# A change to a kernel

A Trainium2 kernel in Tile. Each change is traced through the code before it is run; then its result is given, and at the end why.

## The inputs

From the reference program:

~~~python
D_MODEL = 1024
BATCH = 1
SEQ = 1024
DEPTH = 1
PLE_DIM = 256
POOL_GROUPS = 4
POOL_WIDTH = D_MODEL // 2
POOL_GROUP_DIM = POOL_WIDTH // POOL_GROUPS
POOL_WINDOWS = (2, 4, 8, 16)
MAX_WINDOW = 16
LRU_WIDTH = D_MODEL
LRU_HEADS = 8
LRU_HEAD_DIM = LRU_WIDTH // LRU_HEADS
CONV_WIDTH = 4
LRU_C = 8.0
N_BRANCHES = 2
D_FF = ((8 * D_MODEL // 3 + 255) // 256) * 256
RMS_EPS = 1e-6
IN_COLS = POOL_WIDTH + 2 * LRU_WIDTH + N_BRANCHES * D_MODEL
kernel_name = "hybrid_pool_rglru_gated_block"
_drawn_inputs = setup_inputs
def setup_inputs(seed: int = 0) -> dict:
    key = jax.random.key(seed)
    ks = jax.random.split(key, 32)
    f32 = jnp.float32
    nrm = lambda k, shape, fan_in: jax.random.normal(k, shape, f32) * (fan_in ** -0.5)
    gain = lambda k, shape: 1.0 + 0.02 * jax.random.normal(k, shape, f32)
    small = lambda k, shape: 0.02 * jax.random.normal(k, shape, f32)
    u = jax.random.uniform(ks[14], (DEPTH, LRU_WIDTH), f32, 0.9, 0.999)
    s = u ** (1.0 / LRU_C)
    lru_lambda = jnp.log(s) - jnp.log1p(-s)
    return {
        "x": jax.random.normal(ks[0], (BATCH, SEQ, D_MODEL), f32),
        "p": jax.random.normal(ks[1], (DEPTH, BATCH, SEQ, PLE_DIM), f32),
        "norm1_g": gain(ks[2], (DEPTH, D_MODEL)),
        "w_in": nrm(ks[3], (DEPTH, D_MODEL, IN_COLS), D_MODEL),
        "b_gate": small(ks[4], (DEPTH, N_BRANCHES, D_MODEL)),
        "pool_w": nrm(ks[5], (DEPTH, POOL_GROUPS, POOL_GROUP_DIM, POOL_GROUP_DIM), POOL_GROUP_DIM),
        "pool_scale": 1.0 + 0.1 * jax.random.normal(ks[6], (DEPTH, POOL_WIDTH), f32),
        "pool_proj": nrm(ks[7], (DEPTH, POOL_WIDTH, D_MODEL), POOL_WIDTH),
        "conv_w": nrm(ks[8], (DEPTH, CONV_WIDTH, LRU_WIDTH), CONV_WIDTH),
        "conv_b": small(ks[9], (DEPTH, LRU_WIDTH)),
        "w_rg": nrm(ks[10], (DEPTH, LRU_HEADS, LRU_HEAD_DIM, LRU_HEAD_DIM), LRU_HEAD_DIM),
        "b_rg": small(ks[11], (DEPTH, LRU_HEADS, LRU_HEAD_DIM)),
        "w_ig": nrm(ks[12], (DEPTH, LRU_HEADS, LRU_HEAD_DIM, LRU_HEAD_DIM), LRU_HEAD_DIM),
        "b_ig": small(ks[13], (DEPTH, LRU_HEADS, LRU_HEAD_DIM)),
        "lru_lambda": lru_lambda,
        "lru_proj": nrm(ks[15], (DEPTH, LRU_WIDTH, D_MODEL), LRU_WIDTH),
        "w_out": nrm(ks[16], (DEPTH, D_MODEL, D_MODEL), D_MODEL),
        "norm2_g": gain(ks[17], (DEPTH, D_MODEL)),
        "w_ffn_in": nrm(ks[18], (DEPTH, D_MODEL, 2 * D_FF), D_MODEL),
        "w_ffn_out": nrm(ks[19], (DEPTH, D_FF, D_MODEL), D_FF),
        "ple_norm_g": gain(ks[20], (DEPTH, D_MODEL)),
        "w_ple_gate": nrm(ks[21], (DEPTH, D_MODEL, D_MODEL), D_MODEL),
        "w_ple_proj": nrm(ks[22], (DEPTH, PLE_DIM, D_MODEL), PLE_DIM),
        "final_g": gain(ks[23], (D_MODEL,)),
    }
def setup_inputs(seed=0):
    import zlib
    import numpy as np
    out = dict(_drawn_inputs(seed))
    spreads = {}
    factors = {'norm1_g': 5.045,
     'b_gate': 8.0,
     'b_rg': 8.0,
     'b_ig': 8.0,
     'norm2_g': 4.582,
     'ple_norm_g': 8.0,
     'final_g': 2.904}
    for name, (base, spread) in spreads.items():
        noise = np.random.default_rng([zlib.crc32(name.encode()), seed]).standard_normal(out[name].shape)
        drawn = base * np.exp(spread * noise) if base else spread * noise
        out[name] = __import__('jax').numpy.asarray(drawn.astype(out[name].dtype))
    for name, factor in factors.items():
        out[name] = (out[name] * factor).astype(out[name].dtype)
    return out
~~~

## The kernel

This version passes the check below.

~~~python
from collections import deque
from contextlib import ExitStack
import concourse.bass as bass
import concourse.tile as tile
from concourse import mybir
from concourse._compat import with_exitstack
F32 = mybir.dt.float32
BF16 = mybir.dt.bfloat16
F32R = mybir.dt.float32r
AF = mybir.ActivationFunctionType
ALU = mybir.AluOpType
ET = mybir.EngineType
P = 128
D = 1024
T = 1024
H = 512
KD = D // P
DFF = 2816
NJ = DFF // P
PLE = 256
KP = PLE // P
NG = 4
NH = 8
EPS = 1e-6
LRU_C = 8.0
NA = 51
NWARM = 10
NFIRST = 4
NHOLD = 4
CHUNKS = ((0, 3), (3, 7), (7, 11))
AHEAD = 3
LOADS = 2
RATE = 0.5
C_G1, C_BG, C_PS, C_CW, C_CB, C_BR, C_BI, C_LAM, C_G2, C_G3, C_GF = (
    0, 8, 24, 28, 60, 68, 76, 84, 92, 100, 108)
NCONST = 116
PRODUCT = {1: ("A11", "B11", "A"), 2: ("A12", "B21", "B"), 3: ("S4", "B22", "C"),
           4: ("A22", "T4", "A"), 5: ("S1", "T1", "C"), 6: ("S2", "T2", "A"), 7: ("S3", "T3", "A")}
class Unit:
    def __init__(self, wops, emit, post=None, pre=None, us=2.7):
        self.wops, self.emit, self.post, self.pre, self.us = wops, emit, post, pre, us
        self.ahead, self.loads = AHEAD, LOADS
        self.early = None
@with_exitstack
def hybrid_block(ctx: ExitStack, tc: tile.TileContext, xT, pT, vec, w_in, w_rgig, w_pool,
                 w_pproj, w_lru, w_out, w_fin, w_fout, w_pg, w_pp, outT):
    nc = tc.nc
    act, dve, pool, pe = nc.scalar, nc.vector, nc.gpsimd, nc.tensor
    cp = ctx.enter_context(tc.tile_pool(name="cp", bufs=1))
    ap_ = ctx.enter_context(tc.tile_pool(name="ap", bufs=1))
    dp = ctx.enter_context(tc.tile_pool(name="dp", bufs=1, space=bass.MemoryType.DRAM))
    pp = ctx.enter_context(tc.tile_pool(name="pp", bufs=8, space=bass.MemoryType.PSUM))
    ctx.enter_context(tc.manual_schedule(engines={ET.PE, ET.SP, ET.DVE, ET.Activation, ET.Pool}))
    def at(name, dt=F32):
        return ap_.tile([P, T], dt, name=name, tag="a", bufs=NA)
    def ps():
        return pp.tile([P, H], F32, name="ps", tag="ps")
    def spill(name):
        return dp.tile([P, T], F32, name=name, tag=name)
    LOW, HIGH = slice(0, H), slice(H, T)
    def store(out, x):
        pool.dma_start(out, x)
    warm = cp.tile([P, H], BF16, name="warm")
    dve.memset(warm, 1.0)
    wps = ps()
    for _ in range(NWARM):
        pe.matmul(wps, warm[:, :P], warm, start=True, stop=True)
    cv = cp.tile([P, NCONST], F32, name="cv")
    mean = cp.tile([P, 1], F32, name="mean")
    pool.memset(mean, 1.0 / D)
    ident = cp.tile([P, P], F32, name="ident")
    pool.memset(ident, 1.0)
    pool.affine_select(ident, ident, pattern=[[-1, P]], compare_op=ALU.is_equal, fill=0.0, base=0,
                       channel_multiplier=1)
    icnt = cp.tile([P, 16], F32, name="icnt")
    for t in range(16):
        pool.memset(icnt[:, t:t + 1], 1.0 / (t + 1))
    def col(base, i):
        return cv[:, base + i:base + i + 1]
    def hi(op, x):
        act.copy(op[:, :x.shape[1]], x)
    def lo(op, x):
        n = x.shape[1]
        dve.tensor_tensor(op[:, H:H + n], x, op[:, :n].bitcast(F32), ALU.subtract)
    def split(x, name):
        ops = at(name, F32R), at(name, F32R)
        for op, s in zip(ops, (LOW, HIGH)):
            hi(op, x[:, s])
        for op, s in zip(ops, (LOW, HIGH)):
            lo(op, x[:, s])
        return ops
    def split_scaled(x, scale, name):
        ops = at(name, F32R), at(name, F32R)
        for op, s in zip(ops, (LOW, HIGH)):
            act.activation(op[:, :H], x[:, s], AF.Copy, scale=scale)
        for op, s in zip(ops, (LOW, HIGH)):
            dve.scalar_tensor_tensor(op[:, H:], x[:, s], scale, op[:, :H].bitcast(F32), ALU.mult,
                                     ALU.subtract)
        return ops
    class Raw:
        def __init__(self, src):
            self.src, self.tile = src, None
        def load(self):
            if self.tile is None:
                n = self.src.shape[-1]
                self.tile = at("wr")
                nc.sync.dma_start(self.tile[:, :n], self.src)
    class Direct:
        def __init__(self, raw, a, b):
            self.raw, self.a, self.b = raw, a, b
        def load(self):
            self.raw.load()
        def first(self):
            self.x = self.raw.tile[:, self.a:self.b]
            self.op = at("w", F32R)
            hi(self.op, self.x)
        def second(self):
            lo(self.op, self.x)
            del self.x
    class PairOf:
        def __init__(self, src1, src2, shared, j):
            self.r1, self.r2 = Raw(src1), Raw(src2)
            self.shared, self.j = shared, j
            self.n = src1.shape[-1] // 2
        def place(self, name):
            n = self.n
            if name == "S2":
                t = self.shared[self.j // 2]
                return t[:, :n] if self.j % 2 == 0 else t[:, H:H + n]
            r, right = {"A11": (self.r1, 0), "S3": (self.r1, 0), "A12": (self.r1, 1), "S4": (self.r1, 1),
                        "A21": (self.r2, 0), "S1": (self.r2, 0), "A22": (self.r2, 1)}[name]
            return r.tile[:, right * n:(right + 1) * n]
        def operand(self, name):
            if name == "S2" and self.j // 2 not in self.shared:
                self.shared[self.j // 2] = at("s2")
            for f, out, a, b in {"S1": ((dve.tensor_sub, "S3", "A11", "A21"),
                                        (dve.tensor_add, "S1", "A21", "A22")),
                                 "S2": ((dve.tensor_sub, "S2", "A22", "S3"),),
                                 "S4": ((dve.tensor_sub, "S4", "A12", "S2"),)}.get(name, ()):
                f(self.place(out), self.place(a), self.place(b))
            return at("w", F32R), self.place(name)
    class Sum:
        def __init__(self, pair, name):
            self.pair, self.name = pair, name
        def load(self):
            if self.name in ("A11", "A12"):
                self.pair.r1.load()
            else:
                self.pair.r2.load()
        def first(self):
            self.op, self.x = self.pair.operand(self.name)
            hi(self.op, self.x)
        def second(self):
            lo(self.op, self.x)
            del self.x
    def mm3(bank, wop, c, xop, first, last, more=False):
        a, b = wop[:, c * P:(c + 1) * P], wop[:, H + c * P:H + (c + 1) * P]
        pe.matmul(bank, a, xop[:, :H], start=first, stop=False, skip_group_check=more)
        pe.matmul(bank, a, xop[:, H:], start=False, stop=False, skip_group_check=more)
        pe.matmul(bank, b, xop[:, :H], start=False, stop=last, skip_group_check=more)
    def mm6(banks, wop, c, xops, first, last):
        a, b = wop[:, c * P:(c + 1) * P], wop[:, H + c * P:H + (c + 1) * P]
        for w, s, f, e in ((a, LOW, first, False), (a, HIGH, False, False), (b, LOW, False, last)):
            for bank, xop in zip(banks, xops):
                pe.matmul(bank, w, xop[:, s], start=f, stop=e)
    background = deque()
    have = set()
    credit = [0.0]
    def step(g):
        try:
            return next(g)
        except StopIteration:
            background.remove(g)
            return 0.0
    def run_background(us):
        credit[0] = min(credit[0] + us, 3.0)
        waiting = []
        while credit[0] > 0:
            g = next((g for g in list(background)[:2] if g not in waiting), None)
            if g is None:
                return
            cost = step(g)
            if cost is None:
                waiting.append(g)
            else:
                credit[0] -= cost
                if g in background and len(background) > 1 and background[0] is g:
                    background[0], background[1] = background[1], background[0]
    def force(*keys):
        while any(k not in have for k in keys):
            assert background or inserted, keys
            for g in list(background)[:2]:
                step(g)
            while inserted:
                u = inserted.popleft()
                u.emit()
                u.post()
    def finish(g):
        for _ in g:
            pass
    units = []
    inserted = deque()
    def drive():
        wseq, place = [], {}
        for u in units:
            for w in u.wops:
                if id(w) not in place:
                    place[id(w)] = len(wseq)
                    wseq.append(w)
        loaded = made = done = 0
        at_w = -1
        before = None
        def after():
            if before is not None and before.post is not None:
                before.post()
        for u in units:
            while inserted:
                after()
                before = inserted.popleft()
                before.emit()
            after()
            before = u
            if u.early is not None:
                u.early()
            for w in u.wops:
                at_w = max(at_w, place[id(w)])
            last = min(at_w + u.ahead, len(wseq) - 1)
            while loaded < len(wseq) and loaded <= last + 1 + u.loads:
                wseq[loaded].load()
                loaded += 1
            while done < made and done <= last:
                wseq[done].second()
                done += 1
            while made < len(wseq) and made <= last + 1:
                wseq[made].first()
                made += 1
            while done <= at_w:
                wseq[done].second()
                done += 1
            if u.pre is not None:
                u.pre()
            run_background(u.us * RATE)
            u.emit()
        after()
    def add_square(x, ss, first):
        if first:
            act.activation(ss, x, AF.Square)
        else:
            sq = at("sq")
            act.activation(sq, x, AF.Square)
            dve.tensor_add(ss, ss, sq)
    class Rstd:
        def __init__(self, ss, t0=0, t1=T):
            self.ss, self.t0, self.t1, self.n = ss, t0, t1, (t1 - t0) // P
        def sums(self, last=None):
            n = self.n
            m = ps()
            for i in range(n):
                t = self.t0 + i * P
                pe.matmul(m[:, i:i + 1], self.ss[:, t:t + P], mean, start=True, stop=last is None)
                if last is not None:
                    pe.matmul(m[:, i:i + 1], last[:, i * P:(i + 1) * P], mean, start=False, stop=True)
            sm = cp.tile([P, 3, 8], F32, name="sm", tag="sm", bufs=3)
            v, r, t = (sm[:, i, :n] for i in range(3))
            dve.tensor_scalar(v, m[:, :n], EPS, None, ALU.add)
            act.activation(t, v, AF.Sqrt)
            dve.reciprocal(r, t)
            dve.tensor_mul(t, r, r)
            dve.tensor_mul(t, t, v)
            dve.tensor_scalar(t, t, -0.5, 1.5, ALU.mult, ALU.add)
            dve.tensor_mul(r, r, t)
            self.v, self.r = v, r
        def spread(self, r=None, keep=True):
            r = self.r if r is None else r
            rep = at("rstd") if keep else None
            for b in range(0, self.n, 4):
                bank = ps()
                n = min(4, self.n - b)
                for i in range(n):
                    pe.matmul(bank[:, i * P:(i + 1) * P],
                              r[:, b + i:b + i + 1].broadcast_to([P, P]), ident, start=True, stop=True)
                if not keep:
                    return bank
                act.copy(rep[:, self.t0 + b * P:self.t0 + (b + n) * P], bank[:, :n * P])
            return rep
    class Acts:
        def __init__(self, nk=4):
            self.op, self.a, self.b, self.done, self.nk = {}, {}, {}, set(), nk
            self.steps = [(n, k, s) for n in ORDER for k, s in
                          [(0, 0)] + [p for k in range(1, nk) for p in ((k, 0), (k - 1, 1))] + [(nk - 1, 1)]]
        def source(self, name, k):
            t = (self.b if name in ("B21", "B22") else self.a)[k]
            return t[:, HIGH if name in ("B22", "T3") else LOW]
        def run(self, name, k, second):
            if (name, k, second) in self.done:
                return
            self.done.add((name, k, second))
            x = self.source(name, k)
            if second:
                lo(self.op[name, k], x)
                return
            a = self.a[k]
            if name == "T1":
                dve.tensor_sub(x, a[:, HIGH], x)
            elif name == "T2":
                b = self.b[k]
                dve.tensor_sub(x, b[:, HIGH], x)
                dve.tensor_sub(a[:, HIGH], b[:, HIGH], a[:, HIGH])
            elif name == "T4":
                dve.tensor_sub(x, self.b[k][:, LOW], x)
            self.op[name, k] = at("x" + name, F32R)
            hi(self.op[name, k], x)
        def make(self, name, part=1.0):
            mine = [s for s in self.steps if s[0] == name]
            for s in mine[:-int(-len(mine) * part // 1)]:
                self.run(*s)
    ORDER = ("B11", "T1", "T2", "B21", "T3", "B22", "T4")
    QS = (1, 5, 6, 2, 7, 3, 4)
    def strassen(acts, pairs, out_of, pre=None, nk=4, last=None, groups=None):
        ws = []
        banks = {}
        outs = {}
        n = len(pairs)
        groups = groups or [3] + [2] * ((n - 6) // 2) + [3]
        for size in groups:
            shared = {}
            ws += [PairOf(*p, shared, j) for j, p in enumerate(pairs[len(ws):len(ws) + size])]
        def unit(i, q, where, j, size):
            wname, xname, bname = PRODUCT[q]
            w = Sum(ws[i], wname)
            def emit():
                if (i, bname) not in banks:
                    banks[i, bname] = ps()
                bank = banks[i, bname]
                first = q in (1, 2, 5)
                for k in range(nk):
                    mm3(bank, w.op, k, acts.op[xname, k], first and k == 0, k == nk - 1,
                        not first)
            def post():
                if i not in outs:
                    outs[i] = out_of(i)
                outs[i](q, banks[i, bname])
            u = Unit([w], emit, post, us=0.68 * nk)
            if pre is not None and where == 0:
                u.pre = lambda: pre(q, j, size)
            elif last is not None and where == len(groups) - 1:
                u.pre = lambda: last(q, j, size)
            return u
        i = 0
        for where, size in enumerate(groups):
            units.extend(unit(i + j, q, where, j, size) for q in QS for j in range(size))
            i += size
    def some_operands(acts, k, names):
        for name in names:
            if name == "T2":
                acts.run("T1", k, 0)
                acts.run("T1", k, 1)
            acts.run(name, k, 0)
            yield {"T1": 0.7, "T2": 1.4, "T4": 0.7}.get(name, 0.1)
            yield None
            acts.run(name, k, 1)
            yield 0.7
    def prepare(acts):
        def pre(q, j, size):
            at_q = QS.index(q)
            if j == 0:
                acts.make(ORDER[at_q])
            if at_q + 1 < len(ORDER):
                acts.make(ORDER[at_q + 1], part=(j + 1) / size)
        return pre
    class Plain:
        def __init__(self, then1, then2):
            self.then = then1, then2
            self.z, self.left = None, {2, 3}
        def __call__(self, q, bank):
            if self.z is None:
                self.z = at("z"), at("z")
            self.left.discard(q)
            z1, z2 = self.z
            if q == 1:
                act.copy(z1[:, LOW], bank)
            elif q == 2:
                dve.tensor_add(z1[:, LOW], z1[:, LOW], bank)
            elif q == 6:
                act.copy(z1[:, HIGH], bank)
            elif q == 3:
                dve.tensor_add(z1[:, HIGH], z1[:, HIGH], bank)
            elif q == 5:
                act.copy(z2[:, HIGH], bank)
            elif q == 7:
                dve.tensor_add(z2[:, HIGH], z2[:, HIGH], bank)
            else:
                act.copy(z2[:, LOW], bank)
                self.then[1](z2)
            if q in (2, 3) and not self.left:
                self.then[0](z1)
    ps_raw = [at("pr") for _ in range(KP)]
    xk = [at("x") for _ in range(KD)]
    wpp_ops = [Direct(Raw(w_pp[m]), 0, PLE) for m in range(KD)]
    act.dma_start(cv, vec)
    for k in range(KD):
        nc.sync.dma_start(xk[k], xT[k])
    for k in range(KP):
        nc.sync.dma_start(ps_raw[k], pT[k])
        wpp_ops[k].load()
    for k in range(KP, KD):
        wpp_ops[k].load()
    ss1 = at("ss")
    for k in range(KD):
        add_square(xk[k], ss1, k == 0)
    pops = [(at("p", F32R), at("p", F32R)) for _ in ps_raw]
    for k in range(KP):
        for i in (0, 1):
            for f in (hi, lo):
                f(pops[k][i], ps_raw[k][:, (LOW, HIGH)[i]])
        wpp_ops[k].first()
        wpp_ops[k].second()
    for w in wpp_ops[KP:]:
        w.first()
        w.second()
    e_spill = [spill(f"e{m}") for m in range(KD)]
    norm1 = Rstd(ss1)
    state = {}
    def ple_unit(m):
        banks = []
        w = wpp_ops[m]
        def emit():
            if m == 0:
                norm1.sums()
            banks.extend((ps(), ps()))
            for k in range(KP):
                if k == 1 and m == 2:
                    state["rstd1"] = norm1.spread()
                for bank, xop in zip(banks, pops[k]):
                    mm3(bank, w.op, k, xop, k == 0, k == KP - 1)
        def post():
            e = at("e")
            act.copy(e[:, LOW], banks[0])
            act.copy(e[:, HIGH], banks[1])
            store(e_spill[m], e)
        u = Unit([], emit, post)
        if m < 2:
            u.ahead, u.loads = -2, 6
        else:
            u.ahead = min(2 * m - 4, AHEAD)
        return u
    beside = [ple_unit(m) for m in range(NFIRST, KD)]
    for m in range(NFIRST):
        units.append(ple_unit(m))
    xa = Acts()
    def normed(x, g):
        dve.scalar_tensor_tensor(x, x, g, state["rstd1"], ALU.mult, ALU.mult)
    prepare_x = prepare(xa)
    def pre_z(q, j, size):
        if q == 1 and j:
            for k in (2 * j - 2, 2 * j - 1):
                normed(xk[4 + k], col(C_G1, 4 + k))
                xa.b[k] = xk[4 + k]
        prepare_x(q, j, size)
        if q == 4:
            have.add("xa")
    sc = cp.tile([P, 8, NH], F32, name="sc")
    e_, d_, s_, s2, acc, mx, nsp, psp = (sc[:, i, :] for i in range(8))
    def softplus():
        while "xa" not in have:
            yield None
        lam = cv[:, C_LAM:C_LAM + NH]
        act.activation(e_, lam, AF.Abs)
        act.activation(e_, e_, AF.Exp, scale=-1.0)
        pool.tensor_scalar(d_, e_, 2.0, None, ALU.add)
        yield None
        dve.reciprocal(d_, d_)
        pool.tensor_mul(s_, e_, d_)
        pool.tensor_mul(s2, s_, s_)
        pool.tensor_scalar(acc, s2, 1.0 / 17, 1.0 / 15, ALU.mult, ALU.add)
        for q in (13, 11, 9, 7, 5, 3, 1):
            pool.tensor_mul(acc, acc, s2)
            pool.tensor_scalar(acc, acc, 1.0 / q, None, ALU.add)
        pool.tensor_mul(acc, acc, s_)
        pool.tensor_scalar(mx, lam, -1.0, 0.0, ALU.mult, ALU.max)
        pool.tensor_add(acc, acc, acc)
        pool.tensor_add(acc, acc, mx)
        pool.tensor_scalar(nsp, acc, -LRU_C, None, ALU.mult)
        pool.tensor_scalar(psp, acc, LRU_C, None, ALU.mult)
        yield 0.4
    def kept_operands(a, b, out, k, key):
        acts = Acts(1)
        acts.a[0], acts.b[0] = a, b
        for name in ORDER:
            acts.run(name, 0, 0)
            yield {"T1": 0.7, "T2": 1.4, "T4": 0.7}.get(name, 0.1)
            yield None
            acts.run(name, 0, 1)
            store(out[name, k], acts.op.pop((name, 0)).bitcast(F32))
            yield 0.7
        have.add((key, k))
    class Loaded:
        def __init__(self, src, key, k0, n, order, begin, step):
            self.src, self.key, self.k0, self.op = src, key, k0, {}
            self.order, self.begin, self.step, self.units = order, begin, step, 0
        def load_some(self, every=False):
            n = len(self.order) if every else int((self.units - self.begin) / self.step) + 1
            self.units += 1
            for name, k in self.order[len(self.op):max(n, 0)]:
                force((self.key, self.k0 + k))
                self.op[name, k] = at("l" + name, F32R)
                nc.sync.dma_start(self.op[name, k].bitcast(F32), self.src[name, self.k0 + k])
    gl_spill = [spill(f"gl{c}") for c in range(NH)]
    y_spill = [spill(f"y{c}") for c in range(NH)]
    g_spill = [spill(f"g{i}") for i in range(16)]
    m_spill = [spill(f"mx{i}") for i in range(NG)]
    def chain(c, z):
        while "xa" not in have:
            yield None
        if c % 2:
            for _ in range(5):
                yield None
        xc = at("xc")
        act.activation(xc, z, AF.Identity, scale=col(C_CW, 3 * NH + c), bias=col(C_CB, c))
        yield None
        for j in (2, 1, 0):
            d = 3 - j
            dve.scalar_tensor_tensor(xc[:, d:], z[:, :T - d], col(C_CW, j * NH + c), xc[:, d:],
                                     ALU.mult, ALU.add)
            if j == 2:
                wr = at("wrg")[:, :2 * P]
                nc.sync.dma_start(wr, w_rgig[c])
            yield 1.3
        w = at("wrgo", F32R)
        xo = {0: at("xc0", F32R)}
        hi(w, wr)
        hi(xo[0], xc[:, LOW])
        yield None
        lo(w, wr)
        lo(xo[0], xc[:, LOW])
        yield 1.1
        r, ig = at("r"), at("ig")
        def half(h):
            banks = []
            def emit():
                banks.extend((ps(), ps()))
                for i in (0, 1):
                    mm3(banks[i], w, i, xo[h], True, True)
            def post():
                s = (LOW, HIGH)[h]
                act.activation(r[:, s], banks[0], AF.Sigmoid, bias=col(C_BR, c))
                act.activation(ig[:, s], banks[1], AF.Sigmoid, bias=col(C_BI, c))
                have.add(("rg", c, h))
            return Unit([], emit, post)
        yield None
        inserted.append(half(0))
        xo[1] = at("xc1", F32R)
        hi(xo[1], xc[:, HIGH])
        yield None
        lo(xo[1], xc[:, HIGH])
        yield 0.7
        yield None
        inserted.append(half(1))
        while ("rg", c, 1) not in have:
            yield None
        th, q = at("th"), at("q")
        act.activation(th, r, AF.Tanh, scale=psp[:, c:c + 1])
        act.activation(r, r, AF.Exp, scale=nsp[:, c:c + 1])
        act.activation(q, r, AF.Square)
        dve.tensor_mul(ig, ig, xc)
        yield 1.2
        yield None
        dve.scalar_tensor_tensor(th, q, 1.0, th, ALU.add, ALU.mult)
        dve.tensor_scalar(th, th, 0.0, None, ALU.max)
        yield 1.9
        act.activation(th, th, AF.Sqrt)
        pool.memset(th[:, 0:1], 1.0)
        while ("gl", c) not in have:
            yield None
        gl = at("gl")
        nc.sync.dma_start(gl, gl_spill[c])
        yield None
        dve.tensor_mul(ig, ig, th)
        yield 1.2
        dve.tensor_tensor_scan(ig, r, ig, 0.0, ALU.mult, ALU.add)
        yield 2.3
        dve.tensor_mul(ig, ig, gl)
        yield 1.2
        store(y_spill[c], ig)
        have.add(("y", c))
    wpo = {}
    def pooling(gi, z):
        while "xa" not in have:
            yield None
        w = 2 << gi
        cur = z
        for i in range(gi + 1):
            d = 1 << i
            nxt = at("ws")
            pool.tensor_copy(nxt[:, :d], cur[:, :d])
            dve.tensor_add(nxt[:, d:], cur[:, d:], cur[:, :T - d])
            cur = nxt
            yield 1.3
        wr = at("wrp")[:, :P]
        nc.sync.dma_start(wr, w_pool[:, gi * P:(gi + 1) * P])
        dve.tensor_mul(cur[:, :w], cur[:, :w], icnt[:, :w])
        dve.tensor_sub(cur[:, :w], cur[:, :w], z[:, :w])
        dve.scalar_tensor_tensor(cur[:, w:], cur[:, w:], 1.0 / w, z[:, w:], ALU.mult, ALU.subtract)
        yield 1.6
        wo = at("wpo", F32R)
        xo = {0: at("pl0", F32R)}
        hi(wo, wr)
        hi(xo[0], cur[:, LOW])
        yield None
        lo(wo, wr)
        lo(xo[0], cur[:, LOW])
        yield 0.9
        mx_ = at("mx")
        def half(h):
            bank = []
            def emit():
                bank.append(ps())
                mm3(bank[0], wo, 0, xo[h], True, True)
            def post():
                act.activation(mx_[:, (LOW, HIGH)[h]], bank[0], AF.Copy, scale=col(C_PS, gi))
                if h == 1:
                    store(m_spill[gi], mx_)
                    have.add(("mx", gi))
            return Unit([], emit, post)
        yield None
        inserted.append(half(0))
        xo[1] = at("pl1", F32R)
        hi(xo[1], cur[:, HIGH])
        yield None
        lo(xo[1], cur[:, HIGH])
        yield 0.7
        yield None
        inserted.append(half(1))
        yield 0.1
    ZP, ZL, ZG, ZS = 0, 4, 12, 20
    def then(i):
        def lru(z):
            background.append(chain(i - ZL, z))
            if i == ZL + NH - 1:
                background.append(begin_mixed())
        def pool_(z):
            background.append(pooling(i, z))
        def gelu(z):
            act.activation(z, z, AF.Gelu_apprx_tanh)
            store(gl_spill[i - ZG], z)
            have.add(("gl", i - ZG))
        def gate(z):
            act.activation(z, z, AF.Sigmoid, bias=col(C_BG, i - ZS))
            store(g_spill[i - ZS], z)
        return gate if i >= ZS else gelu if i >= ZG else lru if i >= ZL else pool_
    zs = []
    rest = [(ZS + i, ZS + i + 1) for i in range(0, 16, 2)]
    rest[1:1] = [(ZP, ZP + 1)]
    rest[3:3] = [(ZP + 2, ZP + 3)]
    for c in range(0, NH, 2):
        zs += [(ZL + c, ZL + c + 1), (ZG + c, ZG + c + 1)] + rest[:2]
        rest = rest[2:]
    zs += rest
    background.append(softplus())
    def last_z(q, j, size):
        if q == 6:
            have.add("free")
    strassen(xa, [(w_in[a], w_in[b]) for a, b in zs],
             lambda i: Plain(then(zs[i][0]), then(zs[i][1])), pre_z, last=last_z)
    def early():
        for k in range(4):
            normed(xk[k], col(C_G1, k))
            xa.a[k] = xk[k]
            xa.run("B11", k, 0)
            if k:
                xa.run("B11", k - 1, 1)
        xa.run("B11", 3, 1)
    units[NFIRST].early = early
    for i, u in enumerate(beside):
        units.insert(NFIRST + 1 + 2 * i, u)
    def plain(srcs, nk, xs_of, done, pre=None, side=1, order=None):
        order = order or range(nk)
        mine = {}
        for m, src in enumerate(srcs):
            raws = Raw(src)
            banks = {}
            parts = [(a, min(a + 4, nk)) for a in range(0, nk, 4)]
            for a, b in parts:
                w = Direct(raws, a * P, b * P)
                def emit(m=m, w=w, a=a, b=b, banks=banks):
                    if a == 0:
                        banks[m] = ps(), ps()
                    xs = xs_of()
                    for k in order[a:b]:
                        mm6(banks[m], w.op, k % 4, xs[k], k == order[0], k == order[-1])
                def post(m=m, b=b, banks=banks):
                    if b == nk:
                        done(m, banks[m])
                def before(m=m, a=a):
                    if pre is not None:
                        pre(m, a)
                mine[m, a] = Unit([w], emit, post, before, us=1.36 * (b - a))
        seq = [(m, a) for a, b in parts for m in range(side)]
        seq += [(m, a) for m in range(side, len(srcs)) for a, b in parts]
        units.extend(mine[i] for i in seq)
    mixed, ys = {}, {}
    t0 = {}
    gate_of = {}
    def load_gate(i):
        gate_of[i] = at("g")
        nc.sync.dma_start(gate_of[i], g_spill[i])
    def reload(src, into, key, name):
        x = at(name)
        nc.sync.dma_start(x, src)
        yield None
        yield None
        ops = into[key] = at(name, F32R), at(name, F32R)
        hi(ops[0], x[:, LOW])
        hi(ops[1], x[:, HIGH])
        yield None
        lo(ops[0], x[:, LOW])
        lo(ops[1], x[:, HIGH])
        have.add((name, "op", key))
        yield 1.4
    def begin_mixed():
        while "free" not in have or any(("mx", g) not in have for g in range(NG)):
            yield None
        for gi in range(NG):
            background.append(reload(m_spill[gi], mixed, gi, "mx"))
        load_gate(0)
    def pre_pproj(m, a):
        if m == 0:
            force(*[("y", c) for c in range(NH)], *[("mx", "op", g) for g in range(NG)])
            for c in range(NH):
                background.append(reload(y_spill[c], ys, c, "y"))
        if m + 1 < KD:
            load_gate(m + 1)
    def done_pproj(m, banks):
        g = gate_of.pop(m)
        for b, s in zip(banks, (LOW, HIGH)):
            dve.tensor_mul(g[:, s], g[:, s], b)
        t0[m] = g
    plain([w_pproj[m] for m in range(KD)], NG, lambda: mixed, done_pproj, pre_pproj)
    ms = {}
    def pre_lru(m, a):
        if m == 0 and a == 0:
            force(*[("y", "op", c) for c in range(4)])
            load_gate(8)
        if m == 0 and a == 4:
            force(*[("y", "op", c) for c in range(4, NH)])
        if a == 0 and m + 1 < KD:
            load_gate(8 + m + 1)
    def done_lru(m, banks):
        g = gate_of.pop(8 + m)
        for b, s in zip(banks, (LOW, HIGH)):
            dve.tensor_mul(g[:, s], g[:, s], b)
        dve.tensor_add(g, g, t0.pop(m))
        ms[m] = split(g, "m")
    plain([w_lru[m] for m in range(KD)], KD, lambda: ys, done_lru, pre_lru, 2)
    h_spill = [spill(f"h{m}") for m in range(KD)]
    va = Acts()
    xr = {}
    def load_xr(m):
        xr[m] = at("xr")
        nc.sync.dma_start(xr[m], xT[m])
    def pre_out(m, a):
        if a == 0:
            if m == 0:
                state["ss2"] = at("ss")
                state["rep1"] = norm1.spread()
                load_xr(0)
            if m + 1 < KD:
                load_xr(m + 1)
    def residual(m):
        def then(z):
            h = xr.pop(m)
            for b, s in zip(z, (LOW, HIGH)):
                dve.tensor_add(h[:, s], h[:, s], b)
            store(h_spill[m], h)
            v = at("v")
            dve.scalar_tensor_tensor(v, h, col(C_G2, m), state["rep1"], ALU.mult, ALU.mult)
            if m % 2 == 0:
                va.a[m // 2] = v
                background.append(some_operands(va, m // 2, ("B11", "T1")))
            else:
                va.b[m // 2] = v
                background.append(some_operands(va, m // 2, ("T2",)))
            add_square(h, state["ss2"], m == 0)
            if m == KD - 1:
                state["norm2"] = Rstd(state["ss2"])
        return then
    plain([w_out[m] for m in range(KD)], KD, lambda: ms, lambda m, banks: residual(m)(banks), pre_out, 2)
    f_spill = [spill(f"f{j}") for j in range(NJ)]
    prepare_v = prepare(va)
    def pre_fin(q, j, size):
        prepare_v(q, j, size)
        if q == 5 and j == 0:
            state["norm2"].sums()
            n2 = state["norm2"]
            ratio = cp.tile([P, 8], F32, name="ratio")
            dve.reciprocal(ratio, norm1.r)
            dve.tensor_mul(ratio, ratio, n2.r)
            state["ratio"] = ratio
        if q == 7 and j == 0:
            state["rep2"] = state["norm2"].spread(state["ratio"])
        if q == 4:
            have.add("va")
    class Gated:
        def __init__(self, j):
            self.j, self.g, self.u, self.left = j, None, None, 7
        def __call__(self, q, bank):
            if self.g is None:
                self.g, self.u = at("fg"), at("fu")
            g, u = self.g, self.u
            if q == 1:
                act.copy(g[:, LOW], bank)
            elif q == 2:
                dve.tensor_add(g[:, LOW], g[:, LOW], bank)
            elif q == 6:
                act.copy(g[:, HIGH], bank)
            elif q == 3:
                dve.tensor_add(g[:, HIGH], g[:, HIGH], bank)
            elif q == 5:
                act.copy(u[:, HIGH], bank)
            elif q == 7:
                dve.tensor_add(u[:, HIGH], u[:, HIGH], bank)
            else:
                dve.tensor_mul(u[:, LOW], bank, state["rep2"][:, LOW])
            self.left -= 1
            if not self.left:
                background.append(self.last())
        def last(self):
            while "va" not in have:
                yield None
            rep, g, u = state["rep2"], self.g, self.u
            dve.tensor_mul(g, g, rep)
            act.activation(g, g, AF.Silu)
            dve.tensor_mul(u[:, HIGH], u[:, HIGH], rep[:, HIGH])
            yield 1.9
            yield None
            dve.tensor_mul(u, u, g)
            f_tile[self.j] = u
            yield 1.2
            if self.j % 2:
                k = self.j // 2
                background.append(kept_operands(f_tile.pop(2 * k), f_tile.pop(2 * k + 1), f_spill, k, "f"))
    f_tile = {}
    f_spill = {(n, k): dp.tile([P, T], F32, name=f"f{n}_{k}", tag=f"f{n}_{k}")
               for n in ORDER for k in range(NJ // 2)}
    hs, v2 = {}, {}
    class Residual:
        def __init__(self, c, i):
            self.c, self.i, self.left = c, i, [4, 3]
            if c == 0:
                for m in (2 * i, 2 * i + 1):
                    hs[m] = at("h")
            elif c == 1:
                self.h = at("hr"), at("hr")
                for m, h in zip((2 * i, 2 * i + 1), self.h):
                    nc.sync.dma_start(h, h_spill[m])
        def __call__(self, q, bank):
            h = hs[2 * self.i], hs[2 * self.i + 1]
            for t, s in {1: ((0, LOW),), 2: ((0, LOW),), 6: ((0, HIGH),), 3: ((0, HIGH),),
                         5: ((1, HIGH),), 7: ((1, HIGH),), 4: ((1, LOW),)}[q]:
                if self.c == 0 and q in (1, 5, 6, 4):
                    act.copy(h[t][:, s], bank)
                else:
                    dve.tensor_add(h[t][:, s], h[t][:, s], bank)
                self.left[t] -= 1
                if not self.left[t] and self.c == 1:
                    dve.tensor_add(h[t], h[t], self.h[t])
                if not self.left[t] and self.c == len(CHUNKS) - 1:
                    complete.append(2 * self.i + t)
                    if "room" in have:
                        some_v2()
    complete = deque()
    def some_v2():
        while complete:
            done_fout(complete.popleft())
    def done_fout(m):
        if "ss3" not in state:
            state["ss3"] = at("ss")
            first = True
        else:
            first = False
        v2[m] = split_scaled(hs[m], col(C_G3, m), "v2")
        add_square(hs[m], state["ss3"], first)
    chunks = [Loaded(f_spill, "f", k0, k1 - k0, [(n, k) for n in ORDER for k in range(k1 - k0)],
                     4 if k0 == 0 else 3, 1.1 if k0 == 0 else 0.8) for k0, k1 in CHUNKS]
    def next_chunk(c):
        def last(q, j, size):
            if c < len(CHUNKS):
                chunks[c].load_some()
                return
            if q == QS[3]:
                have.add("room")
            if "room" in have and complete:
                done_fout(complete.popleft())
        return last
    strassen(va, [(w_fin[j], w_fin[NJ + j]) for j in range(NJ)], Gated, pre_fin,
             last=next_chunk(0))
    for c, (k0, k1) in enumerate(CHUNKS):
        def pre_fout(q, j, size, c=c):
            chunks[c].load_some()
        strassen(chunks[c], [(w_fout[2 * i, :, k0 * 2 * P:k1 * 2 * P],
                              w_fout[2 * i + 1, :, k0 * 2 * P:k1 * 2 * P]) for i in range(KD // 2)],
                 lambda i, c=c: Residual(c, i), pre_fout, k1 - k0, next_chunk(c + 1), [2, 2])
    def run_all():
        while background:
            for g in list(background)[:2]:
                step(g)
    es = {}
    def load_e(m):
        es[m] = at("e")
        nc.sync.dma_start(es[m], e_spill[m])
    def ple_gate(m, s, bank, ss, last=False):
        hm = hs[m][:, s]
        g = state["gp"] = at("pg")
        g = g[:, :H]
        dve.tensor_mul(g, bank, state["rstd3"][:, s])
        act.activation(g, g, AF.Sigmoid)
        some()
        dve.tensor_mul(g, g, es[m][:, s])
        dve.tensor_add(hm, hm, g)
        if m == 0:
            act.activation(ss[:, s], hm, AF.Square)
        else:
            sq = at("sq")[:, :H]
            act.activation(sq, hm, AF.Square)
            some()
            if last:
                return sq
            dve.tensor_add(ss[:, s], ss[:, s], sq)
    def put_out(rstd4, m, s):
        hm = hs[m][:, s]
        dve.scalar_tensor_tensor(hm, hm, col(C_GF, m), rstd4, ALU.mult, ALU.mult)
        nc.sync.dma_start(outT[m, :, s], hm)
    todo = deque()
    def some():
        if todo:
            put_out(*todo.popleft())
    def pre_pg(m, a):
        if m == 0 and a == 0:
            run_all()
            state["ss4"] = at("ss4")
            load_e(0)
            load_e(1)
        elif a == 0 and m + 1 < KD:
            load_e(m + 1)
        if m == 0 and a == 4:
            state["norm3"] = Rstd(state["ss3"])
            state["norm3"].sums()
    def done_pg(m, banks):
        if "rstd3" not in state:
            state["rstd3"] = state["norm3"].spread()
        for b, s in zip(banks, (LOW, HIGH)):
            ple_gate(m, s, b, state["ss4"])
    plain([w_pg[m] for m in range(KD - NHOLD)], KD, lambda: v2, done_pg, pre_pg, 3,
          (0, 1, 2, 3, 4, 6, 5, 7))
    tails = {}
    for m in range(KD - NHOLD, KD):
        r = Raw(w_pg[m])
        tails[m] = Direct(r, 0, H), Direct(r, H, T)
    halves = {}
    for p, s in enumerate((LOW, HIGH)):
        for m in range(KD - NHOLD, KD):
            bank = []
            def emit(p=p, m=m, bank=bank):
                bank.append(ps())
                for k in range(KD):
                    if p == 1 and m == KD - NHOLD and k == 5:
                        halves[0] = Rstd(state["ss4"], 0, H)
                        halves[0].sums()
                    mm3(bank[0], tails[m][k // 4].op, k % 4, v2[k][p], k == 0, k == KD - 1)
                if p == 1 and m == KD - NHOLD:
                    rep = halves[0].spread(keep=False)
                    todo.extend((rep, i, LOW) for i in range(KD))
            def post(p=p, m=m, s=s, bank=bank):
                end = p == 1 and m == KD - 1
                sq = ple_gate(m, s, bank[0], state["ss4"], end)
                if not end:
                    some()
                    return
                while todo:
                    some()
                n4 = Rstd(state["ss4"], H, T)
                n4.sums(sq)
                rep = n4.spread(keep=False)
                for i in range(KD):
                    put_out(rep, i, HIGH)
            def pre(p=p, m=m):
                if p == 0 and m + 1 < KD:
                    load_e(m + 1)
            units.append(Unit(list(tails[m]), emit, post, pre, us=5.4))
    drive()
def kernel(**inputs):
    import numpy as np
    import concourse.bacc as bacc
    from concourse.bass_utils import run_bass_kernel_spmd
    a = {k: np.asarray(v) for k, v in inputs.items()}
    def cols(v):
        return v.reshape(-1, P).T
    def tiles(w):
        k, m = w.shape
        return np.ascontiguousarray(
            w.reshape(k // P, P, m // P, P).transpose(2, 1, 0, 3)).reshape(m // P, P, k)
    vec = np.concatenate([
        cols(a["norm1_g"][0]), cols(a["b_gate"][0].reshape(-1)), cols(a["pool_scale"][0]),
        cols(a["conv_w"][0].reshape(-1)), cols(a["conv_b"][0]), cols(a["b_rg"][0].reshape(-1)),
        cols(a["b_ig"][0].reshape(-1)), cols(a["lru_lambda"][0]), cols(a["norm2_g"][0]),
        cols(a["ple_norm_g"][0]), cols(a["final_g"])], axis=1)
    def pairs(w):
        return w.reshape(KD // 2, 2, P, -1).transpose(1, 0, 2, 3).reshape(D, -1)
    blocks = [2 * k + i for k0, k1 in CHUNKS for i in (0, 1) for k in range(k0, k1)]
    arrays = {
        "xT": a["x"][0].T.reshape(KD, P, T),
        "pT": a["p"][0, 0].T.reshape(KP, P, T),
        "vec": vec,
        "w_in": tiles(a["w_in"][0]),
        "w_rgig": np.concatenate([a["w_rg"][0], a["w_ig"][0]], axis=2),
        "w_pool": a["pool_w"][0].transpose(1, 0, 2).reshape(P, NG * P),
        "w_pproj": tiles(a["pool_proj"][0]),
        "w_lru": tiles(a["lru_proj"][0]),
        "w_out": tiles(a["w_out"][0]),
        "w_fin": tiles(pairs(a["w_ffn_in"][0])),
        "w_fout": tiles(a["w_ffn_out"][0].reshape(NJ, P, D)[blocks].reshape(DFF, D)),
        "w_pg": tiles(a["w_ple_gate"][0]),
        "w_pp": tiles(a["w_ple_proj"][0]),
    }
    arrays = {k: np.ascontiguousarray(v) for k, v in arrays.items()}
    nc = bacc.Bacc("TRN2", target_bir_lowering=False, num_devices=1)
    args = [nc.dram_tensor(k, v.shape, F32, kind="ExternalInput").ap() for k, v in arrays.items()]
    args.append(nc.dram_tensor("outT", (KD, P, T), F32, kind="ExternalOutput").ap())
    with tile.TileContext(nc) as tc:
        hybrid_block(tc, *args)
    r = run_bass_kernel_spmd(nc, [arrays], core_ids=[0])
    got = np.asarray(r.results[0]["outT"])
    return np.ascontiguousarray(got.reshape(D, T).T).reshape(1, T, D)
~~~

## The check

Each version is built for the chip and then run in the instruction-level simulator with its race detector on. The run must end, and the outputs must be finite and agree with the reference within bounds. A version can fail by a data race, a semaphore race, a deadlock, NaN or inf, wrong values, a read of memory that it has not written, or a refusal by the build. The simulator fills memory that was never written with NaN and refuses most reads of bytes that still belong to an earlier tile. Tile gives a tile its slot at its first write; tiles of one tag take their slots in the order in which the code first writes them, while other ready work may be reordered; a deadlock over slots is found when the kernel is built.

## Change 1, to the kernel above

~~~diff
--- before.py
+++ after.py
@@ -717,6 +717,15 @@
         lo(ops[1], x[:, HIGH])
         have.add((name, "op", key))
         yield 1.4
+    ya = Acts()
+    def reload_pair(k):
+        t = at("y"), at("y")
+        for i in (0, 1):
+            nc.sync.dma_start(t[i], y_spill[2 * k + i])
+        yield None
+        yield None
+        ya.a[k], ya.b[k] = t
+        yield from some_operands(ya, k, ORDER[:5])
     def begin_mixed():
         while "free" not in have or any(("mx", g) not in have for g in range(NG)):
             yield None
@@ -726,8 +735,8 @@
     def pre_pproj(m, a):
         if m == 0:
             force(*[("y", c) for c in range(NH)], *[("mx", "op", g) for g in range(NG)])
-            for c in range(NH):
-                background.append(reload(y_spill[c], ys, c, "y"))
+            for k in range(NH // 2):
+                background.append(reload_pair(k))
         if m + 1 < KD:
             load_gate(m + 1)
     def done_pproj(m, banks):
@@ -737,21 +746,29 @@
         t0[m] = g
     plain([w_pproj[m] for m in range(KD)], NG, lambda: mixed, done_pproj, pre_pproj)
     ms = {}
-    def pre_lru(m, a):
-        if m == 0 and a == 0:
-            force(*[("y", "op", c) for c in range(4)])
-            load_gate(8)
-        if m == 0 and a == 4:
-            force(*[("y", "op", c) for c in range(4, NH)])
-        if a == 0 and m + 1 < KD:
-            load_gate(8 + m + 1)
-    def done_lru(m, banks):
-        g = gate_of.pop(8 + m)
-        for b, s in zip(banks, (LOW, HIGH)):
-            dve.tensor_mul(g[:, s], g[:, s], b)
-        dve.tensor_add(g, g, t0.pop(m))
-        ms[m] = split(g, "m")
-    plain([w_lru[m] for m in range(KD)], KD, lambda: ys, done_lru, pre_lru, 2)
+    prepare_y = prepare(ya)
+    def gates_of_group(m0):
+        def pre(q, j, size):
+            i = QS.index(q)
+            if m0 == 0:
+                if i == 0 and j == 0:
+                    while len(ya.b) < NH // 2:
+                        for g in list(background)[:2]:
+                            step(g)
+                prepare_y(q, j, size)
+            if j == 0 and i in (2, 3, 4, 5):
+                load_gate(8 + m0 + {2: 0, 3: 2, 4: 1, 5: 3}[i])
+        return pre
+    def merge(m):
+        def then(z):
+            g = gate_of.pop(8 + m)
+            dve.tensor_mul(g, g, z)
+            dve.tensor_add(g, g, t0.pop(m))
+            ms[m] = split(g, "m")
+        return then
+    strassen(ya, [(w_lru[2 * i], w_lru[2 * i + 1]) for i in range(KD // 2)],
+             lambda i: Plain(merge(2 * i), merge(2 * i + 1)), gates_of_group(0),
+             last=gates_of_group(4), groups=[2, 2])
     h_spill = [spill(f"h{m}") for m in range(KD)]
     va = Acts()
     xr = {}
@@ -784,7 +801,8 @@
             if m == KD - 1:
                 state["norm2"] = Rstd(state["ss2"])
         return then
-    plain([w_out[m] for m in range(KD)], KD, lambda: ms, lambda m, banks: residual(m)(banks), pre_out, 2)
+    plain([w_out[m] for m in range(KD)], KD, lambda: ms, lambda m, banks: residual(m)(banks), pre_out, 2,
+          (0, 1, 2, 3, 4, 6, 5, 7))
     f_spill = [spill(f"f{j}") for j in range(NJ)]
     prepare_v = prepare(va)
     def pre_fin(q, j, size):
@@ -1015,7 +1033,7 @@
         "w_rgig": np.concatenate([a["w_rg"][0], a["w_ig"][0]], axis=2),
         "w_pool": a["pool_w"][0].transpose(1, 0, 2).reshape(P, NG * P),
         "w_pproj": tiles(a["pool_proj"][0]),
-        "w_lru": tiles(a["lru_proj"][0]),
+        "w_lru": tiles(pairs(a["lru_proj"][0])),
         "w_out": tiles(a["w_out"][0]),
         "w_fin": tiles(pairs(a["w_ffn_in"][0])),
         "w_fout": tiles(a["w_ffn_out"][0].reshape(NJ, P, D)[blocks].reshape(DFF, D)),
~~~

### Trace

1. The hunks in order.
 - Hunk 1 adds `ya = Acts()` and `reload_pair(k)`: two tag-"a" tiles per pair, loaded from `y_spill`, then operands for `ORDER[:5]`.
 - Hunk 2 queues four `reload_pair` generators in place of eight `reload`.
 - Hunk 3 replaces the plain `w_lru` product by `strassen(... groups=[2, 2])` with `merge` and `gates_of_group`. It touches tag "a" (`NA = 51`), PSUM tag "ps", `gate_of[8..15]` and `t0`.
 - Hunk 4 gives `w_out` the k order (0,1,2,3,4,6,5,7).
 - Hunk 5 permutes the rows of `w_lru` with `pairs`.

2. Row order. `pairs` puts even 128-row blocks first and odd blocks second. `ya.a[k], ya.b[k] = t` holds y[2k] and y[2k+1], so the first half of a weight row meets `a` and the second half meets `b`, as `va` does with `w_fin`. This closes.

3. Gates. For m0=0, `load_gate` runs at i=2,3,4,5 for gates 8, 10, 9, 11. `Plain` calls `merge(0)` after q=3 j=0, `merge(2)` after q=3 j=1, and `merge(1)`, `merge(3)` after q=4. Each gate is loaded earlier; gate 11 is loaded before the q=3 units are posted. For m0=4 the indices end at 15, inside the sixteen `g_spill`. This closes.

4. Does the Python loop `while len(ya.b) < NH // 2` end? Background calls in `pproj` add 2.72 each, capped at 3.0.
 - m=0 and m=1: pairs 0 and 1 take their two `None` yields.
 - m=2: B11. m=3: T1. m=4: T2. m=5: waits. m=6: B21. m=7: T3.
 - Pairs 2 and 3 have not begun, since only `list(background)[:2]` advances.
 - At the first lru unit the loop finishes pairs 0 and 1, removes them, and steps pairs 2 and 3 three times, which sets `ya.b[2]` and `ya.b[3]`. It ends.

5. Operand order. Can `make` and a suspended generator overwrite something too soon? `run` skips anything in `done`. `make(ORDER[at_q])` completes a name for every k before the next name starts, and the generator finishes T1 before T2. T2 rewrites `a` LOW and HIGH once per k. This closes.

6. PSUM: two pairs with banks A, B, C make six banks, under eight. This closes too.

7. Slots of tag "a": does the live set stay within 51? Every operand made in group 0 is read again by the same product in group 1, so none is released in group 0. `t0` holds 8 tiles until `merge`. The 8 raw `ya` tiles stay until T4, since T4 does `dve.tensor_sub(x, self.b[k][:, LOW], x)` with x in `a[k]` LOW. Each `Plain` holds two z tiles.

8. Number the lru units u=0..13 (two per q) and take weight index = u. In `drive`, load reaches u+6, `first` reaches u+4 and `second` reaches u+3. So five "w" tiles are live, u..u+4.
 - Operands made: 14 after u=1, 16 after u=3, 18 after u=5, 20 after u=7.
 - Weight raws: four for group 0. r1 of pair 0 ends with `second` of index 10 (u=7), r1 of pair 1 with index 11 (u=8), r2 of pair 0 with index 12 (u=9), r2 of pair 1 with index 13 (u=10).
 - `s2` ends with `first` of index 11 (u=7).

9. End of u=7: operands 20, raw y 8, `t0` 8, gates 2 (8 and 10), z 4, weight raws 3, w 5. Sum 50, which fits.

10. u=8 (q=7, j=0). The load of index 14 brings r1 of pair 2 (51); `second` of 11 releases r1 of pair 1 (50); `first` of 12 replaces w7 (50). `prepare_y` then does `make("B22", part=0.5)`: the first four of eight steps are (0,0), (1,0), (0,1), (2,0), so three new operands. Then comes `load_gate(9)`. The program-order total is 54.

11. Exceeding 51 in program order is not yet a deadlock, because other engines can run on. What can still be released while ScalarE waits at a B22 copy?
 - B22(0) takes slot 51.
 - TensorE runs u=8 with w8 and T3, none of it behind B22, and releases w8; B22(1) takes it.
 - TensorE runs u=9, also T3 and already split, and releases w9; B22(2) takes it.
 - VectorE does `second` of index 12 at u=9, releasing r2 of pair 0; gate 9 takes it.
 
12. The live set is now operands 23, raw y 8, `t0` 8, gates 3, z 4, weight raws 2 (r1 of pair 2, r2 of pair 1), w 3 (10, 11, 12): 51. The next first writes in code order are r1 of pair 3 (load of index 15 at u=9), w13 and B22(3). Who can free a slot?
 - TensorE's next unit, u=10, is product 3: `("S4", "B22", "C")`. Its loop `for k in range(nk)` needs B22 of k=3, not yet allocated, so w10 stays.
 - VectorE's u=9 list reaches `lo` of B22(3), which waits for `hi` of B22(3). The T4 subtractions that would release `b[k]` come after it. So does `lo` of index 13, which would release r2 of pair 1; it also needs w13.
 - `merge`, which drops `t0`, gates and z1, needs the output of u=10.
 
 `tc.manual_schedule` lists VectorE and ScalarE, so neither can pass its waiting instruction. No release remains.

13. Could the order of first writes alone be to blame? Leaving out r1 of pair 3 and w13, B22(3) alone raises the set to 24+8+8+3+4+2+3 = 52. It does not fit while the others counted here are written before it.

14. Check of the counting on the first phase of the passing kernel, with three pairs in its first group, at B22: operands 24, xk 8, z 6, weights about 9 or 10, `rstd1` 1 or dead. That is about 49, with no `t0` and no gates, so 51 is consistent. The new phase saves a few z and weight tiles but adds eight `t0` and three gates.

15. Remaining: in hunk 4, parts (0,4) and (4,8) take order[4:8] = 4,6,5,7 with `k % 4` columns; first is 0, last is 7. It closes.

16. Weighing: data layout, gates, operand order and PSUM hold. The slot shortage at u=8..10 does not depend on timing: B22(3) waits for a slot, the slots wait for product 3 or T4, and both wait for B22(3). The forecast is a slot deadlock found at build.

Verdict before the run: it deadlocks (chance of passing: 5 in 100).

### Result

The version deadlocked.

~~~text
DeadlockException: Deadlock detected!
Tile wr_4132 (needed by I-4133, InstDMACopy from kernel.py::107) is waiting for a slot of tag 'a' of pool 'ap' (bufs=51); all of that tag's slots are held by g_3237, g_3597, g_3640, g_3675, g_3714, g_3757, g_3802, g_3837, g_4026, g_4067, g_4117, w_4063, w_4085, w_4108, wr_3797, wr_4105, xB11_3677, xB11_3679, xB11_3927, xB11_3929, xB21_3841, xB21_3843, xB21_4024, xB21_4044, xB22_4110, xB22_4112, xB22_4115, xT1_3719, xT1_3722, xT1_3934, xT1_3957, xT2_3763, xT2_3767, xT2_3982, xT2_4003, xT3_3880, xT3_3882, xT3_4065, xT3_4087, y_3599, y_3600, y_3603, y_3604, y_3919, y_3920, y_3923, y_3924, z_3949, [cut]
If the tiles on a line above must be live at the same time, raise bufs= for their tag or give some of them another tag.
  line 1047, in kernel: with tile.TileContext(nc) as tc:
~~~

## Trying a fix

Step 12 found it: `wr_4132` is r1 of pair 3, and the holders include eight old `g` tiles from `t0`, eight `y` and three `xB22`. The list is cut. A repair must park `t0` outside tag "a"; operands and raw `y` are still needed by coming products.

~~~diff
--- before.py
+++ after.py
@@ -744,5 +744,6 @@
         for b, s in zip(banks, (LOW, HIGH)):
             dve.tensor_mul(g[:, s], g[:, s], b)
-        t0[m] = g
+        t0[m] = spill(f"t{m}")
+        store(t0[m], g)
     plain([w_pproj[m] for m in range(KD)], NG, lambda: mixed, done_pproj, pre_pproj)
     ms = {}
@@ -764,5 +765,7 @@
             g = gate_of.pop(8 + m)
             dve.tensor_mul(g, g, z)
-            dve.tensor_add(g, g, t0.pop(m))
+            t = at("t0")
+            nc.sync.dma_start(t, t0.pop(m))
+            dve.tensor_add(g, g, t)
             ms[m] = split(g, "m")
         return then
~~~

Storing the eight products lowers the program-order total after u=8 from 54 to 46 and after u=9 to 47. A merge briefly adds one reload and two `m` tiles, at most 50 after u=10. Group 1 starts with 28 operands, 8 `ms`, 4 raws and 5 w, and reaches 50 when its four z tiles are allocated. The new risks are this narrow margin and untested values of the product behind the deadlock; both look modest. Chance of passing: 86 in 100.

The patched version passed the check.

The run confirms that the build finds slots and that the outputs agree; the patched version was not run on a chip. The patch cures the shortage, giving up residency of the gated products in `t0`. "must park `t0`" is too strong: with `t0` resident, about 54 tiles are live when B22(3) needs its slot, and loading gates 8, 9 and 10 only in `merge` would take three off, leaving 51. That was counted and not run. A smaller `u.ahead` alone is not enough: it saves "w" tiles but frees weight raws later, and by the same count at least 52 remain. "reaches 50" is false: B11's four are released before pair 3's z, so 47.

## Why change 1 failed

The rule stands under "The check": a tile gets its slot at its first write, and tiles of one tag are first written in code order. A tag therefore stalls when every holder waits for something behind the next first write. In the passing kernel `t0[m] = g` stood beside a plain product with sixteen split `y` operands. Each raw `y` was free once it had been split, and there were no further Strassen operands to keep.

On a chip. The build stops while the instructions are being ordered, so no program exists and nothing reaches a chip.

The trace in hindsight. Step 12 decided it, and the recounts of steps 8, 9 (50), 10 (54) and 13 (52) hold. Step 14's "about 49" is a loose estimate of the passing kernel and carried nothing. Step 13's question, whether the order of first writes alone caused it, is answered by its count of 52 only as to r1 of pair 3 and w13, and not by a run. The patched version keeps that order for the other tiles, so its pass shows that a smaller live set is enough. Its pass also supports steps 2, 3, 5 and 15 in the simulator. No step rested on left-out lines.

To carry over. When a change keeps more tiles of one tag live in a phase, add up at each first write the kept operands, the raw inputs still needed, and the older tiles parked across the phase. Where the sum exceeds the slots, check that some holder can be released by work that does not itself wait for that first write.
